# A change to a kernel

A Trainium2 kernel in Tile. Each change is traced through the code before it is run; then its result is given, and at the end why.

## The inputs

From the reference program:

~~~python
D_MODEL = 1024
BATCH = 1
SEQ = 512
DEPTH = 1
CHUNK = 64
Q_BLOCK = 128
NORM_EPS = 1e-5
POOL_WIDTH = D_MODEL // 2
POOL_WINDOWS = (2, 4, 8, 16)
POOL_GROUPS = len(POOL_WINDOWS)
POOL_GROUP_DIM = POOL_WIDTH // POOL_GROUPS
DIFF_HEADS = 4
DIFF_HEAD_DIM = 64
DIFF_V_DIM = 2 * DIFF_HEAD_DIM
DIFF_WIDTH = DIFF_HEADS * DIFF_V_DIM
QK_WIDTH = DIFF_HEADS * 2 * DIFF_HEAD_DIM
MIX_WIDTH = POOL_WIDTH + DIFF_WIDTH
IN_WIDTH = POOL_WIDTH + 2 * QK_WIDTH + DIFF_WIDTH
ROT_DIM = DIFF_HEAD_DIM // 4
ROPE_THETA = 500000.0
MEM_LEN = 256
X_HEADS = 4
X_HEAD_DIM = D_MODEL // X_HEADS
N_EXPERTS = 32
TOP_K = 4
D_EXPERT = D_MODEL
SWIGLU_ALPHA = 1.702
SWIGLU_LIMIT = 7.0
EXPERT_BLOCK = 128
HEAD_DIM = 64
RWKV_HEADS = 12
RWKV_WIDTH = RWKV_HEADS * HEAD_DIM
DECAY_LORA = 64
ICLR_LORA = 64
GATE_LORA = 128
ATTN_GROUPS = ((128, 1), (512, 4), (2048, 16))
HEADS_PER_GROUP = 4
ATTN_HEADS = HEADS_PER_GROUP * len(ATTN_GROUPS)
ATTN_WIDTH = ATTN_HEADS * HEAD_DIM
ATTN_BLOCK = 128
def setup_inputs(seed=0):
    out = dict(first_inputs(seed))
    for name, value in second_inputs(seed + 1).items():
        if name != "x":
            out[name + "_2"] = value
    return out
def setup_inputs(seed=0):
    import zlib
    import numpy as np
    out = dict(_drawn_inputs(seed))
    spreads = {}
    factors = {'lambda_k2': 5.774,
     'xattn_norm_g': 8.0,
     'mem_norm_g': 6.171,
     'b_gu': 32.221,
     'b_down': 35.615,
     'g_post_mix_2': 3.784,
     'w2_2': 8.0,
     'lnx_w_2': 4.282,
     'lnx_b_2': 8.0,
     'g_pre_ffn_2': 2.891,
     'g_post_ffn_2': 3.934,
     'ffn_norm_g': 4.378,
     'b_router': 6.622}
    for name, (base, spread) in spreads.items():
        noise = np.random.default_rng([zlib.crc32(name.encode()), seed]).standard_normal(out[name].shape)
        drawn = base * np.exp(spread * noise) if base else spread * noise
        out[name] = __import__('jax').numpy.asarray(drawn.astype(out[name].dtype))
    for name, factor in factors.items():
        out[name] = (out[name] * factor).astype(out[name].dtype)
    return out
~~~

## The kernel

This version passes the check below. Parts that the changes do not touch are left out, as marked.

~~~python
import math
from contextlib import ExitStack
import ml_dtypes
import numpy as np
import concourse.bass as bass
import concourse.tile as tile
from concourse import mybir
from concourse.masks import make_identity
F32 = mybir.dt.float32
F32R = mybir.dt.float32r
BF16 = mybir.dt.bfloat16
I32 = mybir.dt.int32
# ... lines 13 to 17 left out
DRAM = bass.MemoryType.DRAM
S = 512
D = 1024
NT = 4
KD = 8
M = 256
E = 32
# ... lines 25 to 55 left out
def _consts():
# ... lines 57 to 65 left out
    cnt = np.stack([1.0 / np.minimum(np.arange(1, 17), w).astype(np.float32) for w in (2, 4, 8, 16)])
# ... lines 67 to 174 left out
def run(gen):
    for _ in gen:
        pass
class K:
    def __init__(self, tc, I, out, ctx):
        self.tc, self.nc, self.I, self.out, self.ctx = tc, tc.nc, I, out, ctx
        self.const = ctx.enter_context(tc.tile_pool(name="const", bufs=1))
        self.res = ctx.enter_context(tc.tile_pool(name="res", bufs=1))
        self.vecs = self.const.tile([128, NVEC], F32, name="vecs")
        self.ident = self.const.tile([128, 128], F32, name="ident")
        self.ones = self.const.tile([128, 512], F32, name="ones")
        self.xres = self.res.tile([128, NT, D], F32, name="xres")
        self.psp = ctx.enter_context(tc.tile_pool(name="psp", bufs=8, space=PSUM))
        self.dp = ctx.enter_context(tc.tile_pool(name="dp", bufs=1, space=DRAM))
# ... lines 189 to 191 left out
    def pool(self, c, name, **kw):
        return c.enter_context(self.tc.tile_pool(name=name, bufs=1, reuse_waits="tile", **kw))
# ... lines 194 to 198 left out
    def t(self, name, dt=F32, n=512):
        return self.tp.tile([128, 512], dt, tag="t", name=name, bufs=self.b_t)[:, :n]
    def bank(self):
        return self.psp.tile([128, 512], F32, tag="ps", name="ps")
    def small(self, name, shape, dt=F32, bufs=2):
        return self.mp.tile(shape, dt, tag=name, name=name, bufs=bufs)
    def load_consts(self):
        nc = self.nc
        for tt in range(NT):
# ... lines 208 to 211 left out
        self.mhalf = self.const.tile([128, NT], F32, name="mhalf")
# ... lines 213 to 226 left out
        hi = self.wp.tile([128, self.wide], F32R, tag="whi", name="whi", bufs=self.b_hl)
        lo = self.wp.tile([128, self.wide], F32R, tag="wlo", name="wlo", bufs=self.b_hl)
# ... lines 229 to 231 left out
    def weights(self, aps, n=None, ahead=1):
        q, i = [], 0
        for j in range(len(aps)):
            while i < len(aps) and i <= j + ahead:
                q.append(self.weight(aps[i], n))
                i += 1
            if self.bg is not None:
                self.bg(1.0)
            yield q.pop(0)
    def after(self, f):
        self.later.append(f)
    def run_later(self):
        fs, self.later = self.later, []
        for f in fs:
            f()
    def start(self, gen):
        self.active.append(gen)
        self.advance(gen)
# ... lines 250 to 254 left out
    def step(self):
        for gen in list(self.active):
            self.advance(gen)
    def drain(self):
        while self.active:
            self.step()
# ... lines 261 to 264 left out
        nc.tensor.matmul(ps, ah, bh, start=first, stop=False)
        nc.tensor.matmul(ps, ah, bl, start=False, stop=False)
        nc.tensor.matmul(ps, al, bh, start=False, stop=last)
# ... lines 268 to 270 left out
        for hi, lo in self.weights(wchunks, n, ahead):
# ... lines 272 to 282 left out
    def gemm_N(self, wchunks, x, ntt, evac, n=512, kk=2, tail=1, ahead=1):
        nc = self.nc
        pss = [self.bank() for _ in range(ntt)]
        nch = len(wchunks)
        held = []
        def part(c, hi, lo, tt):
            ts = slice(tt * 128, tt * 128 + 128)
# ... lines 290 to 294 left out
        for c, (hi, lo) in enumerate(self.weights(wchunks, kk * n, ahead)):
# ... lines 296 to 302 left out
        for tt in range(ntt):
# ... lines 304 to 309 left out
    def split(self, hi, lo, src, scale=None):
# ... lines 311 to 317 left out
    def square(self, ss, i, x):
        junk = self.small("junk", [128, 512], BF16, 1)
        self.nc.scalar.activation(out=junk, in_=x, func=AF.Square, accum_out=ss[:, i:i + 1])
    def sums(self):
        return self.small("ss", [128, 2], F32, 8)
# ... lines 323 to 329 left out
    def norm(self, xs, tt, eps, ev, ss=None):
        if ss is None:
            ss = self.sums()
# ... lines 333 to 337 left out
    def scale(self, r):
        dg = self.t("dg", n=128)
        self.nc.vector.tensor_scalar_mul(out=dg, in0=self.ident, scalar1=r)
        return dg
    def turn(self, terms, tt, ev):
        pss = []
        for kq in range(2):
            ps = self.bank()
            for k in range(4):
                c = slice(k * 128, k * 128 + 128)
                for i, (xs, dg) in enumerate(terms):
                    self.nc.tensor.matmul(ps[:, c], xs[kq][:, c], dg, start=i == 0, stop=i == len(terms) - 1)
            pss.append(ps)
        yield
        yield from ev(tt, pss)
    def halves(self, pool, nt, tag="h"):
        hi = [pool.tile([128, 4, nt * 128], F32R, tag=tag, name="hh", bufs=4) for _ in range(2)]
        lo = [pool.tile([128, 4, nt * 128], F32R, tag=tag, name="hl", bufs=4) for _ in range(2)]
        return hi, lo, (lambda k: hi[k // 4][:, k % 4, :], lambda k: lo[k // 4][:, k % 4, :])
    def evac_norm(self, hi, lo, a, b=None):
        nc = self.nc
        def f(tt, pss):
            ts = slice(tt * 128, tt * 128 + 128)
# ... lines 361 to 373 left out
    def x_half(self, tt, hf):
        return self.xres[:, tt, hf * 512:(hf + 1) * 512]
    def x_halves(self, tt):
        return [self.x_half(tt, hf) for hf in range(2)]
    def add_res(self, tt, ps, c0, n=512):
        x = self.xres[:, tt, c0:c0 + n]
        self.nc.vector.tensor_tensor(out=x, in0=x, in1=ps, op=ALU.add)
    def phase1(self):
        nc, tc, I = self.nc, self.tc, self.I
# ... lines 383 to 388 left out
        hi, lo, h = self.halves(hp, NT)
        ev = self.evac_norm(hi, lo, self.vec("attn_norm_g", 0, 8))
        for tt in range(NT):
            self.start(self.norm(self.x_halves(tt), tt, 1e-5, ev))
            self.step()
        self.drain()
        memt = []
        for tt in range(2):
# ... lines 397 to 401 left out
        def pool_evac(g, ps):
# ... lines 403 to 421 left out
            def product():
                ps2 = self.bank()
                nc.tensor.matmul(ps2, wpool[:, g * 128:(g + 1) * 128], mx, start=True, stop=True)
                mixh[g], mixl[g] = self.t("mixh", F32R), self.t("mixl", F32R)
                self.split(mixh[g], mixl[g], ps2, self.vec("pool_scale", g))
# ... lines 427 to 458 left out
        for tt in range(2):
            ss = self.sums()
# ... lines 461 to 469 left out
        at = lambda name, n=512: ap.tile([128, 512], F32, tag="at", name=name, bufs=16)[:, :n]
# ... lines 471 to 483 left out
        ev = self.evac_norm(mhi, mlo, self.vec("mem_norm_g", 0, 8))
        for tt in range(2):
            self.start(self.turn([(memn[tt], self.ident)], tt, ev))
        self.drain()
# ... lines 488 to 513 left out
        def scores(hh, qb):
            n = (qb + 1) * 128
            es, rs = [], []
# ... lines 517 to 546 left out
        def values(hh, aT):
            po = self.bank()
            ss = p.tile([128, NT], F32, tag="dss", name="dss", bufs=2)
# ... lines 550 to 572 left out
        ss = [self.sums() for _ in range(NT)]
        def first(tt, ps):
# ... lines 575 to 597 left out
        hi, lo, h = self.halves(hp, NT)
        ev = self.evac_norm(hi, lo, self.vec("xattn_norm_g", 0, 8))
        def last(tt, ps):
# ... lines 601 to 604 left out
        self.drain()
# ... lines 606 to 630 left out
    def phase2(self, cx, ox, c3, h):
        nc, I = self.nc, self.I
# ... lines 633 to 696 left out
        run(self.gemm_N([I["w_co"][1, c] for c in range(4)], o, NT, lambda tt, ps: self.start(self.route(tt, ps)), tail=3))
        self.drain()
        cx.close()
        self.route_end()
    def route_begin(self):
        nc, I = self.nc, self.I
        self.r = r = {}
        self.cx = ExitStack()
        xp = self.pool(self.cx, "xg", side="right")
        self.xg = [xp.tile([128, D], F32, name=f"xg{j}") for j in range(3)]
# ... lines 707 to 710 left out
        self.cr = ExitStack()
# ... lines 712 to 716 left out
        nc.vector.tensor_tensor(out=wr, in0=wr, in1=self.vec("ffn_norm_g", 0, 8).unsqueeze(2).to_broadcast([128, 8, E]), op=ALU.mult)
        r["wr"] = wr
        r["br"] = p.tile([128, E], F32, name="br")
        nc.scalar.dma_start(out=r["br"], in_=I["b_router"][0].partition_broadcast(128))
        r["bd"] = p.tile([32, D], F32, name="bd")
        nc.scalar.dma_start(out=r["bd"], in_=I["b_down"])
        r["gb"] = [self.t("gb") for _ in range(2)]
        for hf in range(2):
            nc.scalar.dma_start(out=r["gb"][hf], in_=I["rows"][0, hf * 512:(hf + 1) * 512].partition_broadcast(128))
# ... lines 726 to 728 left out
        r["list"] = None
        self.h3d = self.dp.tile([S, D], F32, name="h3d")
        self.gov = self.const.tile([128, NT, E], F32, name="gov")
        self.cmax_i = self.const.tile([128, 1], I32, name="cmax_i")
        self.tok_i = self.const.tile([128, E], I32, name="tok_i")
        self.tok_f = self.const.tile([128, E], F32, name="tok_f")
        self.gate = self.const.tile([128, E], F32, name="gate")
    def route(self, tt, ps):
        nc, tc = self.nc, self.tc
        p, r = self.rp, self.r
        self.add_res(tt, ps, 512)
        x = self.xres[:, tt, :]
        ss = self.sums()
        for hf in range(2):
            self.square(ss, hf, self.x_half(tt, hf))
        rs = self.rstd(ss, 1e-5)
        yield
        xT = [self.t("rxT") for _ in range(2)]
        for kq in range(2):
            ps = self.bank()
            for k in range(4):
                c = (kq * 4 + k) * 128
                nc.tensor.transpose(ps[:, k * 128:(k + 1) * 128], x[:, c:c + 128], self.ident)
            if kq:
                nc.scalar.copy(xT[kq], ps)
            else:
                nc.vector.tensor_copy(xT[kq], ps)
        yield
        pl = self.bank()[:, :E]
        for k in range(KD):
            nc.tensor.matmul(pl, xT[k // 4][:, (k % 4) * 128:(k % 4) * 128 + 128], r["wr"][:, k, :], start=k == 0, stop=k == KD - 1)
        for hf in range(2):
            h3 = self.t("h3")
            nc.vector.scalar_tensor_tensor(out=h3, in0=self.x_half(tt, hf), scalar=rs, in1=r["gb"][hf],
                                           op0=ALU.mult, op1=ALU.mult)
            nc.sync.dma_start(out=self.h3d[tt * 128:(tt + 1) * 128, hf * 512:(hf + 1) * 512], in_=h3)
        yield
        lg = p.tile([128, E], F32, tag="lg", name="lg", bufs=2)
        nc.vector.scalar_tensor_tensor(out=lg, in0=pl, scalar=rs, in1=r["br"], op0=ALU.mult, op1=ALU.add)
# ... lines 768 to 774 left out
        oneh = V[:, :, 2, :]
        nc.vector.tensor_tensor(out=oneh, in0=self.iota[:, :E].unsqueeze(1).to_broadcast([128, 4, E]),
                                in1=ef.unsqueeze(2).to_broadcast([128, 4, E]), op=ALU.is_equal)
        nc.vector.tensor_reduce(out=mask, in_=oneh.rearrange("p k e -> p e k"), axis=AX.X, op=ALU.add)
# ... lines 779 to 782 left out
        nc.scalar.activation(out=gt, in_=top[:, 0:4], func=AF.Exp, bias=gs, accum_out=gsum)
# ... lines 784 to 786 left out
        for t2 in range(tt):
            nc.tensor.matmul(pr, self.ones[:, 0:128], r["mask"][:, t2], start=False, stop=t2 == tt - 1)
        nc.vector.reciprocal(out=gsum, in_=gsum)
        nc.vector.tensor_scalar_mul(out=gt, in0=gt, scalar1=gsum)
        nc.vector.tensor_scalar_mul(out=V[:, :, 0, :], in0=oneh, scalar1=r["tokid"][:, tt:tt + 1])
        nc.vector.tensor_tensor(out=V[:, :, 1, :], in0=oneh, in1=gt.unsqueeze(2).to_broadcast([128, 4, E]), op=ALU.mult)
        yield
        tmk = p.tile([128, 4, E], F32, tag="tmk", name="tmk", bufs=2)
        nc.vector.tensor_tensor(out=tmk, in0=oneh, in1=pr.unsqueeze(1).to_broadcast([128, 4, E]), op=ALU.mult)
        nc.vector.tensor_reduce(out=rk, in_=tmk, axis=AX.X, op=ALU.add)
        sl = self.t("slots")
        nc.vector.tensor_tensor(out=sl.rearrange("p (k s) -> p k s", k=4), in0=self.iota[:, :128].unsqueeze(1).to_broadcast([128, 4, 128]),
                                in1=rk.unsqueeze(2).to_broadcast([128, 4, 128]), op=ALU.is_equal)
        yield
        if r["list"] is None:
            r["list"] = self.bank()
        pl = r["list"][:, :3 * E]
# ... lines 804 to 806 left out
    def route_end(self):
# ... lines 808 to 810 left out
        pl = r["list"]
# ... lines 812 to 817 left out
        self.gather(0)
        self.gather(1)
    def gather(self, e):
        self.nc.gpsimd.indirect_dma_start(
            out=self.xg[e % 3], out_offset=None, in_=self.h3d[:, :],
            in_offset=bass.IndirectOffsetOnAxis(ap=self.tok_i[:, e:e + 1], axis=0),
            bounds_check=S - 1, oob_is_err=False)
    def route_rest(self):
# ... lines 826 to 828 left out
        for tt in range(NT):
            nc.tensor.matmul(pc, self.ones[:, 0:128], r["mask"][:, tt], start=tt == 0, stop=tt == NT - 1)
        cmax = p.tile([128, 1], F32, name="cmax")
        nc.vector.tensor_reduce(out=cmax, in_=pc, axis=AX.X, op=ALU.max)
        nc.vector.tensor_copy(self.cmax_i, cmax)
# ... lines 834 to 837 left out
        for tt in range(NT):
            nc.vector.tensor_reduce(out=gd[:, tt], in_=G[:, tt].rearrange("p k e -> p e k"), axis=AX.X, op=ALU.add)
        pt = self.bank()
        for tt in range(NT):
            nc.tensor.transpose(pt[0:E, tt * 128:(tt + 1) * 128], gd[:, tt], self.ident)
        gT = self.t("gT")[0:E]
        nc.scalar.copy(gT, pt[0:E])
        for tt in range(NT):
            nc.vector.tensor_tensor(out=G[:, tt], in0=G[:, tt], in1=ovm[:, tt].unsqueeze(2).to_broadcast([128, 4, E]), op=ALU.mult)
            nc.vector.tensor_reduce(out=self.gov[:, tt], in_=G[:, tt].rearrange("p k e -> p e k"), axis=AX.X, op=ALU.add)
        for tt in range(NT):
            for hf in range(2):
                ps = self.bank()
                nc.tensor.matmul(ps, gT[:, tt * 128:(tt + 1) * 128], r["bd"][:, hf * 512:hf * 512 + 512], start=True, stop=True)
                self.add_res(tt, ps, hf * 512)
        self.cr.close()
    def ada(self):
        nc, I = self.nc, self.I
        p = self.mp
        c2 = p.tile([128, KD], F32, name="c2")
        nc.scalar.dma_start(out=c2, in_=I["c2"])
        cs = p.tile([128, KD], F32, name="cs")
        nc.scalar.activation(out=cs, in_=c2, func=AF.Silu)
        self.mod = self.const.tile([128, 48], F32, name="mod")
        self.gg = [[self.const.tile([128, 512], F32, name=f"gg{a}{b}") for b in range(2)] for a in range(2)]
        return self.ada_steps(cs)
    def ada_steps(self, cs):
        nc, I = self.nc, self.I
        p = self.mp
        for cc in range(6):
            acc = p.tile([128, 1024], F32, tag="acc", name="acc", bufs=1)
            for k in range(KD):
# ... lines 870 to 873 left out
                else:
                    nc.scalar.mul(raw, raw, cs[:, k:k + 1])
# ... lines 876 to 878 left out
            for j in range(8):
                nc.tensor.matmul(ps[:, j:j + 1], acc[:, j * 128:(j + 1) * 128], self.ones[:, 0:1], start=True, stop=True)
            nc.vector.tensor_tensor(out=self.mod[:, cc * 8:(cc + 1) * 8], in0=ps[:, 0:8], in1=self.vec("b_ada_2", cc * 8, 8), op=ALU.add)
            if cc % 3 == 2:
                a = cc // 3
                for hf in range(2):
                    br = self.t("brow")[0:1]
                    c0 = cc * 1024 + hf * 512
                    nc.scalar.dma_start(out=br, in_=I["b_ada"][:, c0:c0 + 512])
                    ps = self.bank()
                    nc.tensor.matmul(ps, self.ones[:, 0:128], acc[:, hf * 512:hf * 512 + 512], start=True, stop=False)
                    nc.tensor.matmul(ps, self.ones[0:1, 0:128], br, start=False, stop=True)
                    gp = self.t("gp")
                    nc.scalar.dma_start(out=gp, in_=I["rows"][2 + a, hf * 512:(hf + 1) * 512].partition_broadcast(128))
                    nc.vector.tensor_tensor(out=self.gg[a][hf], in0=ps, in1=gp, op=ALU.mult)
            yield 1.0
    def stage_a(self):
        with ExitStack() as c:
            self.pools(c, "A", 28, 4, 3)
            self.bg = Fill(self.ada())
            self.phase2(*self.phase1())
# ... lines 900 to 964 stand in the diff
        for c in range(4):
            cs = slice(c * 512, c * 512 + 512)
            raw = self.t("braw")
            for r0 in (0, 32):
                nc.scalar.dma_start(out=raw[r0:r0 + 32], in_=I["b_gu"][:, cs])
            nc.scalar.copy(bhl[:, cs], raw[0:64])
            nc.gpsimd.tensor_tensor(out=bhl[32:64, cs], in0=raw[32:64], in1=bhl[32:64, cs], op=ALU.subtract)
        sel = xp.tile([64, E], F32R, name="bsel")
        nc.vector.tensor_tensor(out=sel[0:32], in0=self.ident[0:32, 0:32], in1=self.ident[0:32, 32:64], op=ALU.add)
        nc.vector.tensor_tensor(out=sel[32:64], in0=self.ident[32:64, 32:64], in1=self.ident[32:64, 0:32], op=ALU.add)
        self.bhl, self.bsel = bhl, sel
    def bias_mm(self, ps, e, c0):
        self.nc.tensor.matmul(ps, self.bsel[:, e:e + 1].to_broadcast([64, 128]), self.bhl[:, c0:c0 + 512],
                              start=False, stop=True)
    def phase4(self):
        nc, tc, I = self.nc, self.tc, self.I
        p = self.mp
        def xT(e):
            x = self.xg[e % 3]
            hi = [self.t("xTh", F32R) for _ in range(2)]
            lo = [self.t("xTl", F32R) for _ in range(2)]
            for b in range(2):
                ps = self.bank()
                for k in range(4):
# ... lines 989 to 996 stand in the diff
                    kk = 2 * c + k
                    xs = slice((kk % 4) * 128, (kk % 4) * 128 + 128)
                    a = (x[0][kk // 4][:, xs], x[1][kk // 4][:, xs])
                    for g, ps in enumerate(pss):
                        nc.tensor.matmul(ps, a[0], hi[:, k, g], start=kk == 0, stop=False)
                        nc.tensor.matmul(ps, a[0], lo[:, k, g], start=False, stop=False)
# ... lines 1003 to 1011 stand in the diff
            nc.vector.tensor_scalar_min(out=g_, in0=pss[0], scalar1=7.0)
            nc.vector.tensor_scalar(out=u_, in0=pss[1], scalar1=7.0, scalar2=-7.0, op0=ALU.min, op1=ALU.max)
            nc.scalar.activation(out=g_, in_=g_, func=AF.Silu, scale=1.702)
            nc.vector.scalar_tensor_tensor(out=h, in0=u_, scalar=1.0, in1=g_, op0=ALU.add, op1=ALU.mult)
            return h
        def hT(h):
            hi, lo = self.t("hTh", F32R), self.t("hTl", F32R)
            ps = self.bank()
            for k in range(4):
# ... lines 1021 to 1029 stand in the diff
            for g in range(2):
                hi, lo = self.t("yh", F32R), self.t("yl", F32R)
                gate = self.gate[:, e:e + 1]
                if e == E - 1:
                    self.split(hi, lo, py[g], gate)
                else:
                    y = self.t("y")
                    nc.scalar.activation(out=y, in_=py[g], func=AF.Copy, scale=gate)
                    nc.scalar.copy(hi, y)
# ... lines 1039 to 1091 stand in the diff
        nc.vector.scalar_tensor_tensor(out=a, in0=self.mod[:, scale * 8:scale * 8 + 8], scalar=1.0, in1=self.vec(gname, 0, 8),
# ... lines 1093 to 1131 stand in the diff
        DP = self.dp
        t4 = lambda name: sp.tile([128, 1024], F32, tag="t4", name=name, bufs=self.b_t4)
        self.dAM = DP.tile([8, 128, 12, 64], F32, name="dAM")
        self.dMR = DP.tile([8, 128, 12, 64], F32, name="dMR")
        self.dBK = DP.tile([8, 128, 6, 128], F32, name="dBK")
        self.dV = DP.tile([8, 128, 6, 128], F32, name="dV")
        self.dR = DP.tile([8, 128, 6, 64], F32, name="dR")
        self.dN = DP.tile([12, 8, 64, 64], F32, name="dN")
        self.dG = DP.tile([6, 128, 512], F32, name="dG")
        self.dBV = DP.tile([6, 128, 512], F32, name="dBV")
        strict, incl = self.cst(sp, "strict"), self.cst(sp, "incl")
# ... lines 1143 to 1163 left out
        def shift_evac(j, ps):
            f = order[j]
            t = self.t("sh")
            nc.scalar.activation(out=t, in_=ps, func=AF.Copy, scale=omu[:, f:f + 1])
# ... lines 1168 to 1170 left out
        gemm = Fill(self.gemm_T([I["w_sh"][j] for j in range(20)], h, KD, S, shift_evac))
# ... lines 1172 to 1176 left out
        def take(f):
            used.append(f)
            return P.pop(f)
# ... lines 1180 to 1183 left out
        nc.scalar.activation(out=pg, in_=pg, func=AF.Tanh, scale=0.5)
        nc.vector.tensor_scalar(out=pg, in0=pg, scalar1=0.5, scalar2=0.5, op0=ALU.mult, op1=ALU.add)
        W = {}
        def lora(q):
            fs = slice(q * 128, q * 128 + 128)
            ps = self.bank()
            nc.tensor.matmul(ps, wa2[0:64, fs], wa[0:64], start=True, stop=True)
            w = self.t("w")
            nc.scalar.activation(out=w, in_=ps, func=AF.Tanh, bias=hw0[:, q:q + 1], scale=0.5)
            ps = self.bank()
            nc.tensor.matmul(ps, wa2[64:128, fs], wa[64:128], start=True, stop=True)
            a = self.t("a")
            nc.scalar.activation(out=a, in_=ps, func=AF.Tanh, bias=ha0[:, q:q + 1], scale=0.5)
            ps = self.bank()
            nc.tensor.matmul(ps, g2[:, fs], pg, start=True, stop=True)
            gt = self.t("gt")
            nc.scalar.copy(gt, ps)
            nc.sync.dma_start(out=self.dG[q], in_=gt)
            nc.vector.tensor_scalar(out=a, in0=a, scalar1=0.5, scalar2=0.5, op0=ALU.mult, op1=ALU.add)
            nc.scalar.activation(out=w, in_=w, func=AF.Exp, scale=cdec, bias=bdec)
# ... lines 1204 to 1209 left out
            nc.vector.tensor_copy(self.PC[:, q, :].unsqueeze(2), P3[:, :, 63:64])
# ... lines 1211 to 1227 left out
        def operands(q, kk):
            a, Pc, iP = W.pop(q)
# ... lines 1230 to 1243 left out
            for h2 in range(2):
                r = slice(64 * h2, 64 * h2 + 64)
# ... lines 1246 to 1264 left out
        def tokens(q, src, dst):
            nat = t4("nat")
            for b in range(2):
                ps = self.bank()
                for c in range(4):
                    cc = (b * 4 + c) * 128
                    nc.tensor.transpose(ps[:, c * 128:(c + 1) * 128], src[:, cc:cc + 128], self.ident)
                nc.scalar.copy(nat[:, b * 512:(b + 1) * 512], ps)
            nc.sync.dma_start(out=dst[:, :, q, :].rearrange("c p t -> p c t"), in_=nat.rearrange("p (c t) -> p c t", c=8))
        def products(q, AR, BK):
# ... lines 1275 to 1279 left out
            for h2 in range(2):
                own = slice(64 * h2, 64 * h2 + 64)
                oth = slice(64 - 64 * h2, 128 - 64 * h2)
                nc.gpsimd.tensor_copy(AM4[own, :, h2], AR4[own, :, 0, :])
                for b in range(2):
# ... lines 1285 to 1290 left out
                    cs = slice(b * 4, b * 4 + 4)
                    bc = lambda m, r: m[r].unsqueeze(1).to_broadcast([m[r].shape[0], 4, 64])
                    nc.vector.tensor_tensor(out=MR4[:, cs, h2], in0=p4[:, :, 1, :], in1=bc(incl, slice(0, 128)), op=ALU.mult)
                    nc.vector.tensor_tensor(out=AM4[oth, cs, h2], in0=p4[oth, :, 0, :], in1=bc(strict, oth), op=ALU.mult)
                    nc.vector.tensor_tensor(out=NT3[own, cs], in0=p4[own, :, 0, :], in1=bc(strict, own), op=ALU.mult)
            for h2 in range(2):
                own = slice(64 * h2, 64 * h2 + 64)
                nc.sync.dma_start(out=self.dN[2 * q + h2].rearrange("c s t -> s c t"), in_=NT3[own])
            for src, dst in ((MR4, self.dMR), (AM4, self.dAM)):
                nc.sync.dma_start(out=dst[:, :, 2 * q:2 * q + 2, :].rearrange("c p h t -> p c h t"), in_=src)
        lora(0)
        prev = None
        for q in range(7):
# ... lines 1304 to 1306 left out
            if prev is not None:
# ... lines 1308 to 1313 left out
            if prev is not None:
# ... lines 1315 to 1324 left out
    def rwkv_inverse(self, sp):
        nc = self.nc
        DP = self.dp
# ... lines 1328 to 1332 left out
        for b in range(2):
# ... lines 1334 to 1337 left out
            for t in range(1, 32):
                prv = pr[:, :t * t].rearrange("p (s u) -> p s u", s=t)
                nc.vector.tensor_tensor(out=prv, in0=U[:, 0:t, 0:t],
                                        in1=Nt[:, 0:t, t].unsqueeze(1).to_broadcast([96, t, t]), op=ALU.mult)
# ... lines 1342 to 1392 left out
    def rwkv_chain(self, sp):
# ... lines 1394 to 1397 left out
        ch = lambda name: sp.tile([128, 768], F32, tag="ch", name=name, bufs=8)
# ... lines 1399 to 1412 left out
        for c in range(8):
# ... lines 1414 to 1446 left out
            half, cc = c // 4, c % 4
# ... lines 1448 to 1453 left out
    def rwkv_out(self, half):
        nc = self.nc
        hs = slice(half * 256, half * 256 + 256)
# ... lines 1457 to 1469 left out
        ps = self.bank()
        for d in range(3):
            nc.tensor.matmul(ps[0:6], self.ind[:, 6 * d:6 * d + 6], ld[d][2], start=d == 0, stop=d == 2)
        rs = self.t("ors")[0:6]
# ... lines 1474 to 1487 left out
        nc, I = self.nc, self.I
# ... lines 1489 to 1508 left out
        nc, I = self.nc, self.I
# ... lines 1510 to 1518 left out
    def attn(self, sp, ap):
# ... lines 1520 to 1562 left out
        def values(j, pT):
# ... lines 1564 to 1568 left out
            for g in range(2):
                hd = 4 * (g + 1) + j
# ... lines 1571 to 1582 left out
        def step(j, b):
            if s2:
                jb, *a = s2.pop()
                pe.setdefault(jb, []).append(weigh(*a))
            if s1:
                jb, *a = s1.pop()
                s2.append((jb, *exps(*a)))
            if b < 4 and j < 4:
                s1.append((j, *scores(j, b)))
# ... lines 1592 to 1613 left out
    def post_norm(self, tt, y0, ps, gg, ss, out=None):
# ... lines 1615 to 1620 left out
        for hf, y in enumerate((y0, y1)):
# ... lines 1622 to 1626 left out
    def stage_p(self):
        nc, tc, I = self.nc, self.tc, self.I
# ... lines 1629 to 1632 left out
        ch = ExitStack()
        hp = self.pool(ch, "hP", side="right")
        hi, lo, h = self.halves(hp, NT)
# ... lines 1636 to 1693 left out
        with ExitStack() as c2:
# ... lines 1695 to 1699 left out
            for q in range(6):
                for half in range(2):
                    hs = slice(half * 256, half * 256 + 256)
# ... lines 1703 to 1714 left out
            ys, ss = {}, [self.sums() for _ in range(NT)]
            m = (lambda k: mh[k], lambda k: ml[k])
            def first(tt, ps):
# ... lines 1718 to 1723 left out
            ev = self.evac_norm(hi, lo, a, b)
            def last(tt, ps):
# ... lines 1726 to 1728 left out
            self.drain()
        c.close()
        return cf, h
    def stage_f(self, cf, h):
        nc, I = self.nc, self.I
        with ExitStack() as c:
# ... lines 1735 to 1746 left out
            ys, ss = {}, [self.sums() for _ in range(NT)]
# ... lines 1748 to 1756 left out
            for j in range(2):
                parts.clear()
                def last(tt, ps, j=j):
# ... lines 1760 to 1764 left out
            self.drain()
# ... lines 1766 to 1776 left out
    arrays, I = {}, {}
# ... lines 1778 to 1780 left out
        I[name] = nc.dram_tensor("in_" + name, a.shape, mybir.dt.from_np(a.dtype), kind="ExternalInput").ap()
# ... lines 1782 to 1786 left out
~~~

## The check

Each version is built for the chip and then run in the instruction-level simulator with its race detector on. The run must end, and the outputs must be finite and agree with the reference within bounds. A version can fail by a data race, a semaphore race, a deadlock, NaN or inf, wrong values, a read of memory that it has not written, or a refusal by the build. The simulator fills memory that was never written with NaN and refuses most reads of bytes that still belong to an earlier tile. Tile gives a tile its slot at its first write; tiles of one tag take their slots in the order in which the code first writes them, while other ready work may be reordered; a deadlock over slots is found when the kernel is built.

## Change 1, to the kernel above

~~~diff
--- before.py
+++ after.py
@@ -900,65 +900,64 @@
             self.bg.flush()
             self.bg = None
             self.route_rest()
-    def overflow(self):
+    def overflow(self, cnt):
         nc, tc, I = self.nc, self.tc, self.I
-        cnt = nc.values_load(self.cmax_i[0:1, 0:1], min_val=0, max_val=S)
+        xd = self.dp.tile([KD, 128, S], F32, name="ovx")
+        hd = self.dp.tile([KD, 128, S], F32, name="ovh")
         with tc.If(cnt > 128):
-            with ExitStack() as c:
-                p = c.enter_context(tc.tile_pool(name="ov", bufs=1))
-                xT = p.tile([128, KD, S], F32, name="ovx")
+            for tt in range(NT):
+                for b in range(2):
+                    x, xT = self.t("ovr"), self.t("ovt")
+                    nc.sync.dma_start(out=x, in_=self.h3d[tt * 128:(tt + 1) * 128, b * 512:b * 512 + 512])
+                    ps = self.bank()
+                    for k in range(4):
+                        nc.tensor.transpose(ps[:, k * 128:(k + 1) * 128], x[:, k * 128:(k + 1) * 128], self.ident)
+                    nc.scalar.copy(xT, ps)
+                    nc.sync.dma_start(out=xd[b * 4:b * 4 + 4, :, tt * 128:(tt + 1) * 128].rearrange("k p t -> p k t"),
+                                      in_=xT.rearrange("p (k t) -> p k t", k=4))
+            with tc.For_i(0, E, 1) as e:
+                g = self.small("ovg", [128, NT], F32, 1)
+                nc.vector.tensor_copy(g.unsqueeze(2), self.gov[:, :, bass.ds(e, 1)])
+                def product(src, x, bias=None):
+                    pss = [[self.bank() for _ in range(2)] for _ in range(NT)]
+                    for k in range(KD):
+                        xk = self.t("ovk")
+                        nc.sync.dma_start(out=xk, in_=x[k])
+                        for j in range(2):
+                            w = self.t("ovw")
+                            c = (k % 2) * 1024 + j * 512
+                            nc.sync.dma_start(out=w, in_=src(k // 2)[:, c:c + 512])
+                            for tt in range(NT):
+                                nc.tensor.matmul(pss[tt][j], xk[:, tt * 128:(tt + 1) * 128], w, start=k == 0,
+                                                 stop=bias is None and k == KD - 1)
+                    for j in range(2 if bias is not None else 0):
+                        br = self.t("ovb")[0:1]
+                        nc.sync.dma_start(out=br, in_=I["b_gu"][bass.ds(e, 1), bias + j * 512:bias + j * 512 + 512])
+                        for tt in range(NT):
+                            nc.tensor.matmul(pss[tt][j], self.ones[0:1, 0:128], br, start=False, stop=True)
+                    return pss
+                for half in range(2):
+                    pss = product(lambda c: I["w_gu"][bass.ds(e, 1), half, c].squeeze(0), xd, half * 1024)
+                    hs = []
+                    for tt in range(NT):
+                        a, u, hb = self.t("ova"), self.t("ovu"), self.t("ovhb")
+                        nc.vector.tensor_scalar_min(out=a, in0=pss[tt][0], scalar1=7.0)
+                        nc.vector.tensor_scalar(out=u, in0=pss[tt][1], scalar1=7.0, scalar2=-7.0, op0=ALU.min, op1=ALU.max)
+                        nc.scalar.activation(out=a, in_=a, func=AF.Silu, scale=1.702)
+                        nc.vector.scalar_tensor_tensor(out=hb, in0=u, scalar=1.0, in1=a, op0=ALU.add, op1=ALU.mult)
+                        hs.append(hb)
+                    for k in range(4):
+                        ps = self.bank()
+                        for tt in range(NT):
+                            nc.tensor.transpose(ps[:, tt * 128:(tt + 1) * 128], hs[tt][:, k * 128:(k + 1) * 128], self.ident)
+                        hT = self.t("ovhT")
+                        nc.scalar.mul(hT, ps, 1.0 / 1.702)
+                        nc.sync.dma_start(out=hd[half * 4 + k], in_=hT)
+                pss = product(lambda c: I["w_down"][bass.ds(e, 1), c].squeeze(0), hd)
                 for tt in range(NT):
-                    xr = p.tile([128, D], F32, tag="ovr", name="ovr", bufs=1)
-                    nc.sync.dma_start(out=xr, in_=self.h3d[tt * 128:(tt + 1) * 128, :])
-                    for b in range(2):
-                        ps = self.bank()
-                        for k in range(4):
-                            nc.tensor.transpose(ps[:, k * 128:(k + 1) * 128], xr[:, (b * 4 + k) * 128:(b * 4 + k + 1) * 128], self.ident)
-                        nc.scalar.copy(xT[:, b * 4:b * 4 + 4, tt * 128:(tt + 1) * 128], ps.rearrange("p (k t) -> p k t", k=4))
-                with tc.For_i(0, E, 1) as e:
-                    hT = p.tile([128, KD, S], F32, name="ovh")
-                    g = p.tile([128, NT], F32, name="ovg")
-                    nc.vector.tensor_copy(g.unsqueeze(2), self.gov[:, :, bass.ds(e, 1)])
-                    br = p.tile([1, 2 * D], F32, name="ovb")
-                    nc.sync.dma_start(out=br, in_=I["b_gu"][bass.ds(e, 1), :])
-                    def product(src, nch, x, c0=None):
-                        pss = [[self.bank() for _ in range(2)] for _ in range(NT)]
-                        for ch in range(nch):
-                            w = p.tile([128, 2048], F32, tag="ovw", name="ovw", bufs=2)
-                            nc.sync.dma_start(out=w, in_=src(ch))
-                            w4 = w.rearrange("p (k g c) -> p k g c", k=2, g=2)
-                            for k in range(2):
-                                for tt in range(NT):
-                                    for j in range(2):
-                                        nc.tensor.matmul(pss[tt][j], x[:, 2 * ch + k, tt * 128:(tt + 1) * 128], w4[:, k, j],
-                                                         start=ch == 0 and k == 0, stop=c0 is None and ch == nch - 1 and k == 1)
-                        for tt in range(NT if c0 is not None else 0):
-                            for j in range(2):
-                                nc.tensor.matmul(pss[tt][j], self.ones[0:1, 0:128], br[:, c0 + j * 512:c0 + j * 512 + 512],
-                                                 start=False, stop=True)
-                        return pss
-                    for half in range(2):
-                        pss = product(lambda ch: I["w_gu"][bass.ds(e, 1), half, ch].squeeze(0), 4, xT, half * 1024)
-                        hs = []
-                        for tt in range(NT):
-                            a = p.tile([128, 512], F32, tag="ova", name="ova", bufs=2)
-                            u = p.tile([128, 512], F32, tag="ovu", name="ovu", bufs=2)
-                            nc.vector.tensor_scalar_min(out=a, in0=pss[tt][0], scalar1=7.0)
-                            nc.vector.tensor_scalar(out=u, in0=pss[tt][1], scalar1=7.0, scalar2=-7.0, op0=ALU.min, op1=ALU.max)
-                            nc.scalar.activation(out=a, in_=a, func=AF.Silu, scale=1.702)
-                            hb = p.tile([128, 512], F32, tag="ovhb", name="ovhb", bufs=4)
-                            nc.vector.scalar_tensor_tensor(out=hb, in0=u, scalar=1.0, in1=a, op0=ALU.add, op1=ALU.mult)
-                            hs.append(hb)
-                        for k in range(4):
-                            ps = self.bank()
-                            for tt in range(NT):
-                                nc.tensor.transpose(ps[:, tt * 128:(tt + 1) * 128], hs[tt][:, k * 128:(k + 1) * 128], self.ident)
-                            nc.scalar.mul(hT[:, half * 4 + k, :], ps, 1.0 / 1.702)
-                    pss = product(lambda ch: I["w_down"][bass.ds(e, 1), ch].squeeze(0), 4, hT)
-                    for tt in range(NT):
-                        for j in range(2):
-                            x = self.x_half(tt, j)
-                            nc.vector.scalar_tensor_tensor(out=x, in0=pss[tt][j], scalar=g[:, tt:tt + 1], in1=x, op0=ALU.mult, op1=ALU.add)
+                    for j in range(2):
+                        x = self.x_half(tt, j)
+                        nc.vector.scalar_tensor_tensor(out=x, in0=pss[tt][j], scalar=g[:, tt:tt + 1], in1=x, op0=ALU.mult, op1=ALU.add)
     def moe_bias(self, xp):
         nc, I = self.nc, self.I
         bhl = xp.tile([64, 2 * D], F32R, name="bhl")
@@ -989,8 +988,8 @@
                     nc.tensor.transpose(ps[:, k * 128:(k + 1) * 128], x[:, (b * 4 + k) * 128:(b * 4 + k + 1) * 128], self.ident)
                 self.split(hi[b], lo[b], ps)
             return hi, lo
-        def product(pss, chunks, x, last=False):
-            for c, (hi, lo) in enumerate(self.weights(chunks)):
+        def product(pss, weights, x, last=False):
+            for c, (hi, lo) in enumerate(weights):
                 hi = hi.rearrange("p (k g c) -> p k g c", k=2, g=2)
                 lo = lo.rearrange("p (k g c) -> p k g c", k=2, g=2)
                 for k in range(2):
@@ -1003,9 +1002,11 @@
                     for g, ps in enumerate(pss):
                         nc.tensor.matmul(ps, a[1], hi[:, k, g], start=False, stop=last and kk == 7)
                 self.step()
+                if c == 1:
+                    self.run_later()
         def gu(e, x, half):
             pss = [self.bank(), self.bank()]
-            product(pss, [I["w_gu"][e, half, c] for c in range(4)], x)
+            product(pss, self.weights([I["w_gu"][e, half, c] for c in range(4)]), x)
             for g, ps in enumerate(pss):
                 self.bias_mm(ps, e, half * 1024 + g * 512)
             g_, u_, h = self.t("g_"), self.t("u_"), self.t("hb")
@@ -1021,9 +1022,10 @@
                 nc.tensor.transpose(ps[:, k * 128:(k + 1) * 128], h[:, k * 128:(k + 1) * 128], self.ident)
             self.split(hi, lo, ps, 1.0 / 1.702)
             return hi, lo
-        def down(e, hts):
+        def down(e, hts, w=None):
             py = [self.bank(), self.bank()]
-            product(py, [I["w_down"][e, c] for c in range(4)], list(zip(*hts)), True)
+            w = w or self.weights([I["w_down"][e, c] for c in range(4)])
+            product(py, w, list(zip(*hts)), True)
             oneh = self.t("oneh", F32R)
             nc.vector.tensor_scalar(out=oneh, in0=self.iota, scalar1=self.tok_f[:, e:e + 1], scalar2=None, op0=ALU.is_equal)
             ys = []
@@ -1039,53 +1041,77 @@
                     nc.gpsimd.tensor_tensor(out=lo, in0=y, in1=hi, op=ALU.subtract)
                 ys.append((hi, lo))
             return oneh, ys
-        def spread(rows, last=False):
+        def to_tokens(ps, rows, tt, g, start=True):
+            for i, (oneh, ys) in enumerate(rows):
+                for k in range(2):
+                    nc.tensor.matmul(ps, oneh[:, tt * 128:tt * 128 + 128], ys[g][k], start=start and i == 0 and k == 0,
+                                     stop=i == len(rows) - 1 and k == 1)
+        def spread(rows):
             yield
             for tt in range(NT):
-                ts = slice(tt * 128, tt * 128 + 128)
                 for g in range(2):
-                    ps = self.bank()
-                    for i, (oneh, ys) in enumerate(rows):
-                        for k in range(2):
-                            nc.tensor.matmul(ps, oneh[:, ts], ys[g][k], start=i == 0 and k == 0,
-                                             stop=i == len(rows) - 1 and k == 1)
-                    if last:
-                        self.add_res(tt, ps, g * 512)
-                    else:
-                        t = self.t("yt")
-                        nc.scalar.copy(t, ps)
-                        x = self.x_half(tt, g)
-                        nc.gpsimd.tensor_tensor(out=x, in0=x, in1=t, op=ALU.add)
+                    ps, t = self.bank(), self.t("yt")
+                    to_tokens(ps, rows, tt, g)
+                    nc.scalar.copy(t, ps)
+                    x = self.x_half(tt, g)
+                    nc.gpsimd.tensor_tensor(out=x, in0=x, in1=t, op=ALU.add)
                     yield
+        def last_rows(rows):
+            gb = [self.t("fgb") for _ in range(2)]
+            for g in range(2):
+                nc.scalar.dma_start(out=gb[g], in_=I["rows"][1, g * 512:g * 512 + 512].partition_broadcast(128))
+            yield
+            for tt in range(NT):
+                ss = self.fs[:, 4 * tt:4 * tt + 4]
+                for g in range(2):
+                    ps, x = self.bank(), self.x_half(tt, g)
+                    nc.tensor.matmul(ps, self.ident, x, start=True, stop=False)
+                    to_tokens(ps, rows, tt, g, False)
+                    self.square(ss, g, ps)
+                    nc.vector.tensor_tensor(out=x, in0=ps, in1=gb[g], op=ALU.mult)
+                for g in range(2):
+                    self.square(ss, 2 + g, self.x_half(tt, g))
+            yield
+        self.fs = self.const.tile([128, 4 * NT], F32, name="fs")
+        cnt = None
         xs = {0: xT(0)}
         h0, rows = {}, []
-        for e in range(E + 1):
-            if e < E:
-                hA = gu(e, xs[e], 0)
+        for e in range(E):
+            hA = gu(e, xs[e], 0)
+            if e == 0:
+                cnt = nc.values_load(self.cmax_i[0:1, 0:1], min_val=0, max_val=S)
             if e > 0:
                 ht = [hT(t) for t in h0.pop(e - 1)]
-            if e < E:
-                hB = gu(e, xs.pop(e), 1)
-                h0[e] = (hA, hB)
-                if e + 2 < E:
-                    self.gather(e + 2)
-                if e + 1 < E:
-                    xs[e + 1] = xT(e + 1)
+            hB = gu(e, xs.pop(e), 1)
+            h0[e] = (hA, hB)
+            if e + 2 < E:
+                self.gather(e + 2)
+            if e + 1 < E:
+                xs[e + 1] = xT(e + 1)
             if e > 0:
+                if e == E - 1:
+                    last = []
+                    self.after(lambda: last.extend(hT(t) for t in h0.pop(e)))
                 rows.append(down(e - 1, ht))
-                if len(rows) == 2 or e == E:
-                    self.start(spread(rows, e == E))
+                if len(rows) == 2 or e == E - 1:
+                    self.start(spread(rows))
                     rows = []
-            if e == E - 1 and rows:
-                self.start(spread(rows))
-                rows = []
+        w = self.weights([I["w_down"][E - 1, c] for c in range(4)], ahead=2)
+        first = next(w)
+        self.drain()
+        self.overflow(cnt)
+        def again():
+            yield first
+            yield from w
+        g = last_rows(rows)
+        self.start(g)
+        rows.append(down(E - 1, last, again()))
         self.drain()
     def stage_m(self):
         with ExitStack() as c:
             self.pools(c, "M", 24, 4, 3, 2048)
             self.phase4()
         self.cx.close()
-        self.overflow()
     def mod_cols(self, gname, shift, scale):
         nc = self.nc
         a = self.small("modA", [128, KD], F32, 2)
@@ -1093,39 +1119,25 @@
                                        op0=ALU.add, op1=ALU.mult)
         return a, self.mod[:, shift * 8:shift * 8 + 8]
     def combine(self, ev):
-        nc, I = self.nc, self.I
-        with ExitStack() as c:
-            cp = self.pool(c, "comb")
-            gb = cp.tile([128, D], F32, name="fgb")
-            nc.scalar.dma_start(out=gb, in_=I["rows"][1, :].partition_broadcast(128))
-            def chain(tt):
-                x = self.x_halves(tt)
-                ss = [self.sums() for _ in range(2)]
-                for hf in range(2):
-                    self.square(ss[0], hf, x[hf])
-                    nc.vector.tensor_tensor(out=x[hf], in0=x[hf], in1=gb[:, hf * 512:hf * 512 + 512], op=ALU.mult)
-                yield
-                for hf in range(2):
-                    self.square(ss[1], hf, x[hf])
-                m = cp.tile([128, 2], F32, tag="m", name="m", bufs=NT)
-                r = cp.tile([128, 2], F32, tag="r", name="r", bufs=NT)
-                for i in range(2):
-                    nc.gpsimd.tensor_scalar(out=m[:, i:i + 1], in0=ss[i][:, 0:1], scalar1=ss[i][:, 1:2], scalar2=1.0 / D,
-                                            op0=ALU.add, op1=ALU.mult)
-                nc.gpsimd.tensor_scalar_add(out=m[:, 0:1], in0=m[:, 0:1], scalar1=1e-5)
-                nc.gpsimd.tensor_scalar(out=m[:, 1:2], in0=m[:, 0:1], scalar1=1e-6, scalar2=m[:, 1:2], op0=ALU.mult, op1=ALU.add)
-                nc.gpsimd.tensor_tensor(out=r[:, 1:2], in0=m[:, 1:2], in1=self.mhalf[:, 0:1], op=ALU.pow)
-                rs.append((m, r))
-                yield
-                yield from self.turn([(x, self.scale(r[:, 1:2]))], tt, ev)
-            rs = []
-            for tt in range(NT):
-                self.start(chain(tt))
-                self.step()
-            self.drain()
-            for tt, (m, r) in enumerate(rs):
-                nc.gpsimd.tensor_tensor(out=r[:, 0:1], in0=m[:, 0:1], in1=self.mhalf[:, 0:1], op=ALU.pow)
-                nc.gpsimd.tensor_scalar_mul(out=self.xres[:, tt, :], in0=self.xres[:, tt, :], scalar1=r[:, 0:1])
+        nc = self.nc
+        s = self.fs.rearrange("p (t i h) -> p t i h", t=NT, i=2)
+        m = self.small("fm", [128, NT, 2], F32, 1)
+        r = self.small("fr", [128, NT, 2], F32, 1)
+        def chain(tt):
+            for i in range(2):
+                nc.gpsimd.tensor_scalar(out=m[:, tt, i:i + 1], in0=s[:, tt, i, 0:1], scalar1=s[:, tt, i, 1:2], scalar2=1.0 / D,
+                                        op0=ALU.add, op1=ALU.mult)
+            nc.gpsimd.tensor_scalar_add(out=m[:, tt, 0:1], in0=m[:, tt, 0:1], scalar1=1e-5)
+            nc.gpsimd.tensor_scalar(out=m[:, tt, 1:2], in0=m[:, tt, 0:1], scalar1=1e-6, scalar2=m[:, tt, 1:2], op0=ALU.mult, op1=ALU.add)
+            nc.gpsimd.tensor_tensor(out=r[:, tt, 1:2], in0=m[:, tt, 1:2], in1=self.mhalf[:, 0:1], op=ALU.pow)
+            yield
+            yield from self.turn([(self.x_halves(tt), self.scale(r[:, tt, 1:2]))], tt, ev)
+        for tt in range(NT):
+            self.start(chain(tt))
+        self.drain()
+        nc.gpsimd.tensor_tensor(out=r[:, :, 0], in0=m[:, :, 0], in1=self.mhalf, op=ALU.pow)
+        for tt in range(NT):
+            nc.gpsimd.tensor_scalar_mul(out=self.xres[:, tt, :], in0=self.xres[:, tt, :], scalar1=r[:, tt, 0:1])
     def rwkv_prep(self, h, sp, fill):
         nc, tc, I = self.nc, self.tc, self.I
         p = self.mp
~~~

### Trace

**Step 1. Hunks in order.**
- `overflow(cnt)`: the `ov` pool goes. DRAM tiles `ovx` and `ovh` are added, and the [128, 512] work tiles move to tag `t`, with 8 PSUM banks as before, inside `tc.If` and `tc.For_i`.
- `product(pss, weights, x, last)`: takes a generator, and calls `self.run_later()` after chunk 1.
- `gu`: passes `self.weights(...)` itself.
- `down(e, hts, w=None)`: accepts a weight generator.
- `to_tokens`, `spread`, `last_rows`: the spread is split. The last expert's combination starts from an identity matmul of the residual, and fills `fs` and scales `xres`.
- Main loop: runs E trips, with `cnt` loaded at e = 0, `last` built through `after`, then a tail with `first`, `drain`, `overflow`, `last_rows` and `down(E - 1)`.
- `stage_m`: no separate overflow call.
- `combine`: reads `self.fs` and uses `fm` and `fr` in place of its own squares and pool.

**Step 2. Overflow: PSUM and slots.**
`product` takes 4 × 2 = 8 banks, the full `bufs=8` of `psp`. Is any bank still live outside? `self.drain()` runs before `self.overflow(cnt)`, and the `py` banks of expert 31 are made after it, so none is pending. After the gate/up product the banks are read by `tensor_scalar_min` and `tensor_scalar` for tt = 0..3, and only then does a transpose ask for a ninth bank, whose slot is by then free in program order.

On tag `t`, `last` holds four tiles (two halves, hi and lo). The loop adds four `ovhb`, plus short-lived `ova`, `ovu`, `ovhT`, `ovk`, `ovw` and `ovb`. If the 24 in `pools(c, "M", 24, 4, 3, 2048)` is `b_t`, that fits; the signature is left out.

**Step 3. Overflow: indices.**
For k the old column offset inside a 2048-wide chunk was (k%2)·1024 + j·512, from `"p (k g c)"` with k=2, g=2, c=512. The new `c = (k % 2) * 1024 + j * 512` with chunk `k // 2` agrees at k = 0, 3 and 7. `ovx` is written at `xd[b*4:b*4+4, :, tt*128:...]` as k, p, t and read as `x[k]`, [128, 512]. All eight k and all four tt are covered. `ovh` receives `hd[half * 4 + k]`, k = 0..3, both halves, before the down product reads it. Both tiles are tracked DRAM tiles, written before read inside the same block.

**Step 4. The count register.**
`cnt = nc.values_load(self.cmax_i[0:1, 0:1], ...)` occurs at e = 0. `cmax_i` is written by `nc.vector.tensor_copy(self.cmax_i, cmax)` in `route_rest`, called in `stage_a` ahead of `stage_m`. The writer comes first.

**Step 5. The deferred `hT`.**
At e = 31 the lambda `last.extend(hT(t) for t in h0.pop(e))` is queued, and `down(30, ht)` calls `run_later` after chunk 1. The captured `e` is still 31, and `h0[31]` was set a few lines earlier. `last` then has two (hi, lo) pairs, as `list(zip(*hts))` needs. `self.later` is emptied by `run_later`, so it fires once.

**Step 6. Pairing of rows.**
e = 1 leaves one row; e = 2 makes two and starts a spread, with `rows = []`. A middle trip, e = 16, pairs experts 14 and 15. At e = 30 experts 28 and 29 go. At e = 31 `down(30)` is alone and `e == E - 1` starts `spread(rows)`, after which `rows` is a fresh empty list. Experts 0..30 are thus all added to `xres`, and `self.drain()` finishes that.

**Step 7. The prefetched weights.**
`weights(..., ahead=2)` at j = 0 loads chunks 0, 1 and 2 and yields chunk 0 into `first`. `again` yields `first`, then resumes at j = 1, which loads chunk 3 after chunk 0's matmuls have been written. If the 3 in `pools` is `b_hl`, three pairs are live and the fourth waits on chunk 0 only. No cycle. `w = w or ...` keeps a generator, since it is truthy.

**Step 8. The last combination.**
The tail reads:
`g = last_rows(rows)`, `self.start(g)`, `rows.append(down(E - 1, last, again()))`, `self.drain()`.
Does `last_rows` see expert 31's row?

`rows` is the empty list from step 6, shared by reference. `start` does `self.active.append(gen)` and `self.advance(gen)`, so `g` runs to its first `yield`, having issued the two `fgb` loads. It remains in `active`.

Python now evaluates `down(E - 1, last, again())` before `append`. `down` calls `product(py, w, ...)`, whose chunk loop ends every trip with `self.step()`. `step` is `for gen in list(self.active): self.advance(gen)`. The body of `advance` is left out, but `drain`, `while self.active: self.step()`, shows that stepping is what moves a generator on.

Chunk 0: after its matmuls, `step` advances `g` past the first `yield`. The next code is the whole `for tt in range(NT)` loop, with no yield inside, and `rows` has length 0.

- tt = 0, g = 0: `nc.tensor.matmul(ps, self.ident, x, start=True, stop=False)` puts `xres` in the bank. `to_tokens` loops over `enumerate([])` and issues nothing. `self.square` reads `ps`, and `x` becomes `ps * gb`.
- tt = 2 and tt = 3 go the same way, and `fs` columns 0..15 are filled.

Chunk 1: `step` moves `g` past its second `yield`, so it ends. Chunks 2 and 3 find nothing. Then `down` builds `oneh` and `ys`, and the row is appended to a list that no generator will read. The final `drain` has nothing to run.

**Step 9. Is expert 31 added elsewhere?**
`overflow` adds through `self.gov`, the gates masked by `ovm`, only under `cnt > 128`. `route_rest` adds only the `bd` product. `combine` reads `xres` and `fs` and adds no expert. So expert 31's gated output for its listed tokens is lost.

**Step 10. Does something sound earlier?**
The banks hold a group whose matmul never had `stop=True` and are then read. The Trainium skill's PSUM page says that setting `last_mm` has no observable effect on hardware and that hardware allows a synchronised read of a partial sum, so on a chip the data read is the finite residual. Whether the check objects is not shown.

**Step 11. Combine.**
`fs` is viewed as `"p (t i h)"`: column 4·tt + 2·i + h. `square(ss, g, ps)` fills i = 0 and `square(ss, 2 + g, ...)` fills i = 1, both halves, so all 16 columns are written. `mhalf` is [128, 4], matching `m[:, :, 0]`. These operands are SBUF ones on `gpsimd`, which is allowed. Nothing non-finite arises here.

**Step 12. Weighing.**
The certain fault is step 8, fixed by Python order on every schedule: expert 31 is missing. With 4 of 32 experts per token, about one token in eight loses one of its four expert terms, before both the norm sums and the second block. The output should be finite and visibly off for those tokens. A complaint over the unclosed group is a smaller possibility. The forecast is wrong values.

Verdict before the run: it gives wrong values (chance of passing: 5 in 100).

### Result

The version deadlocked.

~~~text
DeadlockException: Deadlock detected!
Tile whi_14924 (needed by I-14926, InstTensorCopy from kernel.py::229) is waiting for a slot of tag 'whi' (without tag= or offset=, a tile's tag is its name) of pool 'wpM' (bufs=3); all of that tag's slots are held by whi_14175, whi_14181, whi_14187.
Tile ovr_14242 (needed by I-14241, BassTileConditionalBlock from kernel.py::907) is waiting for a slot of tag 't' of pool 'tpM' (bufs=24); only 4 of that tag's slots are held (by hTh_14111, hTh_14120, hTl_14112, hTl_14121), but this control-flow block can't start until as many are free as its body uses.
If the tiles on a line above must be live at the same time, raise bufs= for their tag or give some of them another tag.
  line 1795, in kernel: with tile.TileContext(nc) as tc:
~~~

## Trying a fix

The second line names tag `t` (bufs=24): the `tc.If` block waits although only four slots are held, by two `hTh` and two `hTl`. That leaves 20 free, so the body needs more than 20. The four are `last`, built during `down(E - 2)` and read only by `down(E - 1)`, whose `py` banks follow the block's banks in tag `ps`. Block and reader wait on each other. The `whi` line follows: three chunks prefetched by `ahead=2` fill bufs=3, and the fourth waits on chunk 0's matmuls. Moving overflow onto tag `t` set this off. It needs a place with no live `t` tile: ahead of `xT(0)`. Building `last` later would still hold `hA` and `hB`. Step 8's fault also stands: `down` advances `last_rows` before its row exists.

~~~diff
--- before.py
+++ after.py
@@ -1074,11 +1074,10 @@
             yield
         self.fs = self.const.tile([128, 4 * NT], F32, name="fs")
-        cnt = None
+        cnt = nc.values_load(self.cmax_i[0:1, 0:1], min_val=0, max_val=S)
+        self.overflow(cnt)
         xs = {0: xT(0)}
         h0, rows = {}, []
         for e in range(E):
             hA = gu(e, xs[e], 0)
-            if e == 0:
-                cnt = nc.values_load(self.cmax_i[0:1, 0:1], min_val=0, max_val=S)
             if e > 0:
                 ht = [hT(t) for t in h0.pop(e - 1)]
@@ -1100,11 +1099,11 @@
         first = next(w)
         self.drain()
-        self.overflow(cnt)
         def again():
             yield first
             yield from w
         g = last_rows(rows)
+        next(g)
+        rows.append(down(E - 1, last, again()))
         self.start(g)
-        rows.append(down(E - 1, last, again()))
         self.drain()
     def stage_m(self):
~~~

Before `xT(0)` no expert tile holds tag `t`, so all 24 slots can be free, and the overflow's sums reach `xres` in another order only. `next(g)` issues the `fgb` loads without listing the generator; `start(g)` then emits the sums once expert 31's row is present. The remaining risks are a tile from the left-out setup that is live across the block, or a slot count inside the body. Neither looks likely from the printed lines. Chance of passing: 77 in 100.

The patched version passed the check.

The run confirms that the build finds slots for the block ahead of `xT(0)`, and that the outputs agree with the reference within bounds; the patched version was not run on a chip. Whether `cnt` exceeds 128 on the check's inputs is not printed, so the run need not have tested the block's sums at their new place. It cures the slot cycle, but gives up the count's later load, after the first `gu`, and any overlap of the block with the last expert's weight prefetch. The `next(g)` and `start(g)` hunk was not run alone, so its need rests on step 8's reading and on `advance`, whose body is left out. A place with no live `t` tile was not the only cure: the message also offers another tag.

## Why change 1 failed

The deciding rule comes from the message: this control-flow block enters only when as many slots of tag `t` are free as its whole body uses. Tiles of that tag that are written before the block, not used in it and last read behind it therefore count against the body.

The body takes its [128, 512] work tiles through `self.t`: 16 before the loop, 42 per half and 24 in the down product, 124 in all. The message gives no figure for the slots that they share, but it must exceed the 20 left free, so reuse inside the body does not leave room for the four tiles held outside.

Before the change the block had its own pool, `ov`, and was called after `self.phase4()`, so no expert tile shared its tag or waited across it.

The second fault has its own rule: a generator in `active` is advanced by each `self.step()` that `down` makes, so `g`, with only one `yield` before its reads, must not be listed before the row that it reads is appended.

On a chip. The build stops while the instructions are being ordered, so no program exists and nothing reaches a chip.

On a chip. The build stops while the instructions are being ordered, so no program exists and nothing reaches a chip.

The trace in hindsight. Step 2 went wrong: it said of `last` and the loop's tiles, "that fits". It counted tiles live at one moment, as if the body took slots one instruction at a time, and left out `ovr` and `ovt`. Tile schedules an `If` body as one unit, so the question was what the body claims on entry while tiles wait for a reader beyond it. The order of `last`, `self.overflow(cnt)` and `down(E - 1, ...)` was printed.

Step 7's "No cycle" also failed: the fourth chunk does wait on chunk 0 only, but nobody asked where chunk 0's matmuls stand relative to the block.

Step 8's reasoning holds, though the build stopped earlier and its fault was not run. The patched version lacks that fault, because `next(g)` keeps `g` out of `active` and `self.start(g)` follows the append. Step 12 ranked it first, and the only other failure it named was a complaint over the unclosed group, not one over slots.

To carry over. When a control-flow block stands between the writing and the last reading of tiles, and its body draws on the same tag, compare the slots the body claims as a whole, rather than its peak of live tiles, with those that the tiles held across it leave free.
